# Paged-attention cache loads: keys moved to gpsimd indirect DMAs, values moved to page-sized sync-queue DMAs, with matching index tables and probability transposes

A Trainium2 kernel in raw Bass, reviewed for correctness before it was run.

## The reference

~~~python
import functools
import jax
import jax.numpy as jnp
from jax import lax
import numpy as np
D_MODEL = 1024
BATCH = 1
SEQ = 512
DEPTH = 2
DEC_BATCH = 8
DEC_SEQ = 4
PAST_LEN = 2048
PAGE_SIZE = 128
N_AB = (DEPTH + 1) // 2
N_C = DEPTH // 2
CONV_W = D_MODEL // 2
CONV_K = 3
N_HEADS = 8
NOPE_DIM = 64
ROPE_DIM = 32
V_DIM = 64
KV_RANK = 256
Q_RANK = 384
ROPE_THETA = 10000.0
ATTN_SCALE = (NOPE_DIM + ROPE_DIM) ** -0.5
Q_BLOCK = 128
MIX_WIDTH_AB = CONV_W + N_HEADS * V_DIM
IN_AB = 3 * CONV_W + Q_RANK + KV_RANK + ROPE_DIM
CHUNK = 128
GMLP_WIDTH = D_MODEL
GMLP_GROUPS = 8
GMLP_GROUP_W = GMLP_WIDTH // GMLP_GROUPS
D_FF = 4 * D_MODEL
PLE_DIM = 256
EPS = 1e-6
kernel_name = 'hybrid_conv_mla_gmlp_decoder_step'
def _rms(x, g):
    xf = x.astype(jnp.float32)
    y = xf * lax.rsqrt(jnp.mean(xf * xf, axis=-1, keepdims=True) + EPS)
    return (y * g.astype(jnp.float32)).astype(x.dtype)
def _split_last(z, sizes):
    parts, off = [], 0
    for s in sizes:
        parts.append(z[..., off:off + s])
        off += s
    return parts
def _rope_tables(pos):
    inv = ROPE_THETA ** (-jnp.arange(0, ROPE_DIM, 2, dtype=jnp.float32) / ROPE_DIM)
    ang = pos.astype(jnp.float32)[:, None] * inv[None, :]
    return jnp.cos(ang), jnp.sin(ang)
def _rope(x, cos, sin):
    half = ROPE_DIM // 2
    shape = (1, cos.shape[0]) + (1,) * (x.ndim - 3) + (half,)
    c = cos.reshape(shape)
    s = sin.reshape(shape)
    xf = x.astype(jnp.float32)
    x1, x2 = xf[..., :half], xf[..., half:]
    return jnp.concatenate([x1 * c - x2 * s, x2 * c + x1 * s], axis=-1).astype(x.dtype)
def _mla_attend_causal(q_lat, q_pe, ckv, kpe):
    b, t, h, r = q_lat.shape
    n_blk = t // Q_BLOCK
    qb = q_lat.reshape(b, n_blk, Q_BLOCK, h, r).transpose(1, 0, 2, 3, 4)
    pb = q_pe.reshape(b, n_blk, Q_BLOCK, h, ROPE_DIM).transpose(1, 0, 2, 3, 4)
    kpos = jnp.arange(t)
    def block(args):
        ql, qp, i = args
        s = jnp.einsum('bqhr,bkr->bhqk', ql, ckv) + jnp.einsum('bqhp,bkp->bhqk', qp, kpe)
        qpos = i * Q_BLOCK + jnp.arange(Q_BLOCK)
        s = jnp.where(kpos[None, :] <= qpos[:, None], s.astype(jnp.float32) * ATTN_SCALE, -jnp.inf)
        pr = jax.nn.softmax(s, axis=-1).astype(ckv.dtype)
        return jnp.einsum('bhqk,bkr->bqhr', pr, ckv)
    o = lax.map(block, (qb, pb, jnp.arange(n_blk)))
    return o.transpose(1, 0, 2, 3, 4).reshape(b, t, h, r)
def _mla_attend_paged(q_lat, q_pe, ckv, kpe, pool_ckv, pool_kpe, page_table):
    b, t, h, r = q_lat.shape
    past_c = pool_ckv[page_table]
    past_p = pool_kpe[page_table]
    n_pages, page = past_c.shape[1], past_c.shape[2]
    n_past = n_pages * page
    s_past = (jnp.einsum('bthr,bnsr->bhtns', q_lat, past_c)
              + jnp.einsum('bthp,bnsp->bhtns', q_pe, past_p)).reshape(b, h, t, n_past)
    s_new = jnp.einsum('bthr,bkr->bhtk', q_lat, ckv) + jnp.einsum('bthp,bkp->bhtk', q_pe, kpe)
    causal = jnp.tril(jnp.ones((t, t), dtype=bool))
    s_new = jnp.where(causal, s_new.astype(jnp.float32) * ATTN_SCALE, -jnp.inf)
    s = jnp.concatenate([s_past.astype(jnp.float32) * ATTN_SCALE, s_new], axis=-1)
    pr = jax.nn.softmax(s, axis=-1).astype(ckv.dtype)
    pr_past = pr[..., :n_past].reshape(b, h, t, n_pages, page)
    return (jnp.einsum('bhtns,bnsr->bthr', pr_past, past_c)
            + jnp.einsum('bhtk,bkr->bthr', pr[..., n_past:], ckv))
def _conv_mla_mixer(a, conv_prev, cos, sin, w_in, conv_w, q_norm, w_uq, kv_norm, w_uk, w_uv, w_out, attend):
    b, t, _ = a.shape
    hc, gc, gb, cq, ckv, kpe = _split_last(a @ w_in, (CONV_W, CONV_W, CONV_W, Q_RANK, KV_RANK, ROPE_DIM))
    up = jnp.concatenate([conv_prev, gc * hc], axis=1)
    conv = conv_w[0] * up[:, 0:t]
    for k in range(1, CONV_K):
        conv = conv + conv_w[k] * up[:, k:k + t]
    y_conv = gb * conv
    conv_state = up[:, t:]
    ckv = _rms(ckv, kv_norm)
    kpe = _rope(kpe, cos, sin)
    q = (_rms(cq, q_norm) @ w_uq).reshape(b, t, N_HEADS, NOPE_DIM + ROPE_DIM)
    q_nope = q[..., :NOPE_DIM]
    q_pe = _rope(q[..., NOPE_DIM:], cos, sin)
    q_lat = jnp.einsum('bthn,rhn->bthr', q_nope, w_uk)
    o_lat = attend(q_lat, q_pe, ckv, kpe)
    y_att = jnp.einsum('bthr,rhv->bthv', o_lat, w_uv).reshape(b, t, N_HEADS * V_DIM)
    y = jnp.concatenate([y_conv, y_att], axis=-1) @ w_out
    return y, conv_state, ckv, kpe
def _chunk_gmlp_mixer(a, w_in, v_norm, w_s, b_s, w_out):
    b, t, _ = a.shape
    z = jax.nn.gelu(a @ w_in, approximate=False)
    u = z[..., :GMLP_WIDTH]
    v = _rms(z[..., GMLP_WIDTH:], v_norm)
    n_chunks = -(-t // CHUNK)
    vp = jnp.pad(v, ((0, 0), (0, n_chunks * CHUNK - t), (0, 0)))
    vp = vp.reshape(b, n_chunks, CHUNK, GMLP_GROUPS, GMLP_GROUP_W)
    ws = jnp.where(jnp.tril(jnp.ones((CHUNK, CHUNK), dtype=bool)), w_s, jnp.zeros_like(w_s))
    s = jnp.einsum('gts,bcsgd->bctgd', ws, vp) + b_s.T[None, None, :, :, None]
    s = s.reshape(b, n_chunks * CHUNK, GMLP_WIDTH)[:, :t]
    return (u * s) @ w_out, v
def _sqrelu_mlp(a, w1, w2):
    hid = jnp.maximum(a @ w1, 0)
    return (hid * hid) @ w2
def _trunk(x, p, pos0, conv_prev, attend_fns, prm):
    b, t, _ = x.shape
    cos, sin = _rope_tables(pos0 + jnp.arange(t, dtype=jnp.int32))
    h = x
    conv_out, ckv_out, kpe_out, v_out = [], [], [], []
    for i in range(DEPTH):
        j = i // 2
        a = _rms(h, prm['norm_mix'][i])
        if i % 2 == 0:
            y, cs, ckv, kpe = _conv_mla_mixer(
                a, conv_prev[j], cos, sin, prm['w_in_ab'][j], prm['conv_w'][j], prm['q_norm'][j],
                prm['w_uq'][j], prm['kv_norm'][j], prm['w_uk'][j], prm['w_uv'][j], prm['w_out_ab'][j],
                attend_fns[j])
            conv_out.append(cs)
            ckv_out.append(ckv)
            kpe_out.append(kpe)
        else:
            y, v = _chunk_gmlp_mixer(a, prm['w_in_c'][j], prm['v_norm'][j], prm['w_s'][j],
                                     prm['b_s'][j], prm['w_out_c'][j])
            v_out.append(v)
        h = h + y
        h = h + _sqrelu_mlp(_rms(h, prm['norm_ffn'][i]), prm['w_ff1'][i], prm['w_ff2'][i])
        gate = jax.nn.sigmoid(_rms(h, prm['norm_ple'][i]) @ prm['w_ple_gate'][i])
        h = h + gate * (p[i] @ prm['w_ple'][i])
    return _rms(h, prm['norm_f']), conv_out, ckv_out, kpe_out, v_out
def setup_inputs(seed: int = 0) -> dict:
    key = jax.random.key(seed)
    k = jax.random.split(key, 29)
    f32 = jnp.float32
    def nrm(kk, shape, scale):
        return jax.random.normal(kk, shape, f32) * scale
    def gain(kk, shape):
        return 1.0 + 0.05 * jax.random.normal(kk, shape, f32)
    n_pages = PAST_LEN // PAGE_SIZE
    n_used = DEC_BATCH * n_pages
    n_pool = n_used + n_used // 4
    page_table = jax.random.permutation(k[5], n_pool)[:n_used].reshape(DEC_BATCH, n_pages).astype(jnp.int32)
    return {
        'x_prompt': nrm(k[0], (BATCH, SEQ, D_MODEL), 1.0),
        'x_sample': nrm(k[1], (DEC_BATCH, DEC_SEQ, D_MODEL), 1.0),
        'cache_ckv': nrm(k[2], (N_AB, n_pool, PAGE_SIZE, KV_RANK), 1.0),
        'cache_kpe': nrm(k[3], (N_AB, n_pool, PAGE_SIZE, ROPE_DIM), 1.0),
        'state_conv': nrm(k[4], (N_AB, DEC_BATCH, CONV_K - 1, CONV_W), 1.0),
        'page_table': page_table,
        'p_prompt': nrm(k[6], (DEPTH, BATCH, SEQ, PLE_DIM), 1.0),
        'p_sample': nrm(k[7], (DEPTH, DEC_BATCH, DEC_SEQ, PLE_DIM), 1.0),
        'norm_mix': gain(k[8], (DEPTH, D_MODEL)),
        'w_in_ab': nrm(k[9], (N_AB, D_MODEL, IN_AB), D_MODEL ** -0.5),
        'conv_w': nrm(k[10], (N_AB, CONV_K, CONV_W), CONV_K ** -0.5),
        'q_norm': gain(k[11], (N_AB, Q_RANK)),
        'w_uq': nrm(k[12], (N_AB, Q_RANK, N_HEADS * (NOPE_DIM + ROPE_DIM)), Q_RANK ** -0.5),
        'kv_norm': gain(k[13], (N_AB, KV_RANK)),
        'w_uk': nrm(k[14], (N_AB, KV_RANK, N_HEADS, NOPE_DIM), KV_RANK ** -0.5),
        'w_uv': nrm(k[15], (N_AB, KV_RANK, N_HEADS, V_DIM), KV_RANK ** -0.5),
        'w_out_ab': nrm(k[16], (N_AB, MIX_WIDTH_AB, D_MODEL), MIX_WIDTH_AB ** -0.5),
        'w_in_c': nrm(k[17], (N_C, D_MODEL, 2 * GMLP_WIDTH), D_MODEL ** -0.5),
        'v_norm': gain(k[18], (N_C, GMLP_WIDTH)),
        'w_s': nrm(k[19], (N_C, GMLP_GROUPS, CHUNK, CHUNK), CHUNK ** -0.5),
        'b_s': 1.0 + 0.02 * jax.random.normal(k[20], (N_C, GMLP_GROUPS, CHUNK), f32),
        'w_out_c': nrm(k[21], (N_C, GMLP_WIDTH, D_MODEL), GMLP_WIDTH ** -0.5),
        'norm_ffn': gain(k[22], (DEPTH, D_MODEL)),
        'w_ff1': nrm(k[23], (DEPTH, D_MODEL, D_FF), D_MODEL ** -0.5),
        'w_ff2': nrm(k[24], (DEPTH, D_FF, D_MODEL), D_FF ** -0.5),
        'norm_ple': gain(k[25], (DEPTH, D_MODEL)),
        'w_ple_gate': nrm(k[26], (DEPTH, D_MODEL, D_MODEL), D_MODEL ** -0.5),
        'w_ple': nrm(k[27], (DEPTH, PLE_DIM, D_MODEL), PLE_DIM ** -0.5),
        'norm_f': gain(k[28], (D_MODEL,)),
    }
def reference(x_prompt, x_sample, cache_ckv, cache_kpe, state_conv, page_table, p_prompt, p_sample,
              norm_mix, w_in_ab, conv_w, q_norm, w_uq, kv_norm, w_uk, w_uv, w_out_ab,
              w_in_c, v_norm, w_s, b_s, w_out_c, norm_ffn, w_ff1, w_ff2, norm_ple, w_ple_gate, w_ple, norm_f):
    prm = dict(norm_mix=norm_mix, w_in_ab=w_in_ab, conv_w=conv_w, q_norm=q_norm, w_uq=w_uq,
               kv_norm=kv_norm, w_uk=w_uk, w_uv=w_uv, w_out_ab=w_out_ab, w_in_c=w_in_c,
               v_norm=v_norm, w_s=w_s, b_s=b_s, w_out_c=w_out_c, norm_ffn=norm_ffn, w_ff1=w_ff1,
               w_ff2=w_ff2, norm_ple=norm_ple, w_ple_gate=w_ple_gate, w_ple=w_ple, norm_f=norm_f)
    conv_zero = jnp.zeros((x_prompt.shape[0], CONV_K - 1, CONV_W), x_prompt.dtype)
    y_prompt, conv_p, ckv_p, kpe_p, _ = _trunk(
        x_prompt, p_prompt, 0, [conv_zero] * N_AB, [_mla_attend_causal] * N_AB, prm)
    attend_s = [functools.partial(_mla_attend_paged, pool_ckv=cache_ckv[j], pool_kpe=cache_kpe[j],
                                  page_table=page_table) for j in range(N_AB)]
    y_sample, conv_s, ckv_s, kpe_s, v_s = _trunk(
        x_sample, p_sample, PAST_LEN, [state_conv[j] for j in range(N_AB)], attend_s, prm)
    conv_prompt = jnp.stack(conv_p)
    conv_sample = jnp.stack(conv_s)
    ckv_prompt = jnp.stack(ckv_p)
    kpe_prompt = jnp.stack(kpe_p)
    ckv_sample = jnp.stack(ckv_s)
    kpe_sample = jnp.stack(kpe_s)
    v_sample = jnp.stack(v_s)
    return (y_prompt, y_sample, conv_prompt, conv_sample, ckv_prompt, kpe_prompt, ckv_sample, kpe_sample, v_sample)
_drawn_inputs = setup_inputs
def setup_inputs(seed=0):
    import zlib
    import numpy as np
    out = dict(_drawn_inputs(seed))
    spreads = {}
    factors = {'cache_kpe': 4.731, 'q_norm': 8.0, 'b_s': 23.213, 'norm_ple': 20.516}
    for name, (base, spread) in spreads.items():
        noise = np.random.default_rng([zlib.crc32(name.encode()), seed]).standard_normal(out[name].shape)
        drawn = base * np.exp(spread * noise) if base else spread * noise
        out[name] = jnp.asarray(drawn.astype(out[name].dtype))
    for name, factor in factors.items():
        out[name] = (out[name] * factor).astype(out[name].dtype)
    return out
~~~

## The kernel before

This version passed the check below.

Parts that the change does not touch are left out, as marked.

~~~python
from contextlib import ExitStack
import numpy as np
import concourse.bass as bass
from concourse import mybir
P = 128
D = 1024
KD = D // P
TP, NB, TD = 512, 8, 4
TS = NB * TD
T = TP + TS
TH = T // 2
CW, H, NOPE, ROPE, VD, R, QR = 512, 8, 64, 32, 64, 256, 384
PAGE, NPG, POOL, PAST = 128, 16, 160, 2048
DFF, PLE = 4096, 256
EPS = 1e-6
SCALE = float(NOPE + ROPE) ** -0.5
UNIT = 2048
SLOTS = 4
U_INAB, N_INAB = 0, 9
U_OUTAB = U_INAB + N_INAB
U_FFN = [U_OUTAB + 4, 0]
U_PLE = [U_FFN[0] + 32, 0]
U_INC = U_PLE[0] + 5
U_OUTC = U_INC + 8
U_FFN[1] = U_OUTC + 4
U_PLE[1] = U_FFN[1] + 32
N_UNITS = U_PLE[1] + 5
T_N0 = 0
T_INAB = 1
T_NQ = T_INAB + 18
T_NKV = T_NQ + 1
T_UQ = T_NKV + 1
T_UK = T_UQ + 8
T_UV = T_UK + 4
T_OUTAB = T_UV + 4
T_N1 = T_OUTAB + 8
T_PP = [T_N1 + 1, 0]
T_NP = [T_PP[0] + 8, 0]
T_GATE = [T_NP[0] + 1, 0]
T_N3 = T_GATE[0] + 8
T_INC = T_N3 + 1
T_NV = T_INC + 16
T_SP = T_NV + 1
T_OUTC = T_SP + 16
# ... lines 45 to 48 left out
T_NF = T_GATE[1] + 8
H_OUTAB = 0
H_FFN = [8, 0]
H_GATE = [16, 0]
H_OUTC = 24
H_FFN[1] = 32
H_GATE[1] = 40
NPR = H * 4
ORDER = P1, P3, P2, P6, P5, P7, P4 = range(7)
READ = [P2, P6, P3, P7, P5, P4]
GROUPS = 32
BANKS = 6
# ... lines 61 to 67 left out
def tiles_through(u):
    for first, tile, per in ((U_PLE[1] + 1, T_GATE[1], 2), (U_PLE[1], T_PP[1], 8),
                             (U_OUTC, T_OUTC, 2), (U_INC, T_INC, 2), (U_PLE[0] + 1, T_GATE[0], 2),
                             (U_PLE[0], T_PP[0], 8), (U_OUTAB, T_OUTAB, 2),
                             (U_INAB, T_INAB, 2)):
        if u >= first:
            return tile + per * (u - first + 1)
def build(nc, a):
    F = mybir.dt.float32
    ACT = mybir.ActivationFunctionType
    ALU = mybir.AluOpType
    AX = mybir.AxisListType.X
    ctx = ExitStack()
    with ctx:
        def sb(name, shape, dt=F):
            return ctx.enter_context(nc.sbuf_tensor(name, shape, dt))
        def sem(name):
            return ctx.enter_context(nc.semaphore(name))
        h = sb("h", [P, KD, T])
        A = sb("A", [P, KD, T])
        B = sb("B", [P, KD, T])
        XIN, HID = (A, B), (B, A)
        ring = sb("ring", [P, SLOTS, UNIT])
        rbuf = sb("rbuf", [P, 2, T])
        sq = sb("sq", [P, 2, T])
        ssum = sb("ssum", [P, T])
        rstd = sb("rstd", [P, T])
        stage = sb("stage", [P, 18, T])
        attw = sb("attw", [P, 6400])
        S = sb("S", [P, 10240])
        gains = sb("gains", [P, 84])
        ones = sb("ones", [P, P])
        ident = sb("ident", [P, P])
        masks = sb("masks", [P, 2 * P + 96])
        small = sb("small", [P, 96])
        pt = sb("pt_ids", [1, NB * NPG], mybir.dt.int32)
        vidx = sb("vidx", [P, 2, 64], mybir.dt.int32)
        psum = ctx.enter_context(nc.psum_tensor("psum", [P, 8, 512], F))
        gain = lambda n, k: gains[:, 8 * n + k:8 * n + k + 1]
        qgain = lambda k: gains[:, 64 + k:65 + k]
        kvgain = lambda k: gains[:, 67 + k:68 + k]
        tap = lambda i, c: gains[:, 69 + 4 * i + c:70 + 4 * i + c]
        cmask = masks[:, 0:P]
        smask = masks[:, P:P + 64].rearrange("p (g k) -> p g k", g=2)
        bmask = masks[0:32, P + 64:P + 96]
        tri = masks[:, P + 96:]
        wuq = attw[:, 0:3072].rearrange("p (k m) -> p k m", k=3)
        wuk = attw[:, 3072:4096].rearrange("p (k m) -> p k m", k=2)
        wuv = attw[:, 4096:5120].rearrange("p (k m) -> p k m", k=2)
        wukT = attw[0:64, 0:2048].rearrange("p (h r) -> p h r", h=H)
        wsS = attw[0:32, 0:256].rearrange("p (g t) -> p g t", g=8)
        wsT = attw[:, 256:1280].rearrange("p (g t) -> p g t", g=8)
        bias = attw[:, 1280:2560].rearrange("p (g t) -> p g t", g=8)
        wsM = attw[:, 2560:3584].rearrange("p (g t) -> p g t", g=8)
        wsSM = attw[0:32, 3584:3840].rearrange("p (g t) -> p g t", g=8)
        up = S[:, 0:2248].rearrange("p (c t) -> p c t", c=4)
        UPS = TP + 2
        acc = S[:, 2304:2304 + T]
        ups = lambda c, o, n: up[:, c, UPS:UPS + 48].rearrange("p (b t) -> p b t", b=NB)[:, :, o:o + n]
        tok = lambda x: x.rearrange("p (b t) -> p b t", b=NB)
        kring = S[0:96, 0:4 * 1536].rearrange("p (s b c n) -> p s b c n", s=4, b=4, c=3)
        vring = S[:, 6144:10240].rearrange("p (s b n) -> p s b n", s=2, b=4)
        rope = B
        Q = A
        flat = stage[:, :, :].rearrange("p c t -> p (c t)")
        K = flat[:, 0:4096].rearrange("p (h n) -> p h n", h=H)
        vtok = flat[:, 4096:6144].rearrange("p (i n) -> p i n", i=4)
        ckv_tok = flat[0:32, 6144:6400]
        PW = PAST + 32
        Ps = flat[:, 0:PW]
        PTs = flat[:, PW:PW + 2176].rearrange("p (g r) -> p g r", g=17)
        olat = flat[:, 4256:4256 + 512].rearrange("p (c r) -> p c r", c=2)
# ... lines 140 to 150 left out
        quarter = lambda u, i, j: ring[:, u % SLOTS, :].rearrange("p (c j i m) -> p c j i m", c=4, j=2, i=2)[:, :, j, i, :]
        wsum = lambda g, n: S[:, 2048 * (g % 2):2048 * (g % 2) + 2048].rearrange("p (n c m) -> p n c m", n=4, c=4)[:, n - 1]
        work = lambda n: S[:, 4096 + TH * n:4096 + TH * n + TH]
        p1_of, c11_of, c12_of = (lambda g: work(g % 2)), (lambda g: work(2 + g % 2)), (lambda g: work(4 + g % 2))
        u2, u3, u4, c2 = work(6), work(7), work(8), work(9)
        stage_f = stage[:, :, :].rearrange("p c t -> p (c t)")
        XT = stage_f[:, 0:16 * TH].rearrange("p (n c t) -> p n c t", n=4, c=4)
        HT = stage_f[:, 16 * TH:32 * TH].rearrange("p (n c t) -> p n c t", n=4, c=4)
        bank = lambda g, n: psum[:, (7 * g + n) % BANKS, 0:TH]
        N1, N2 = slice(0, TH), slice(TH, T)
        slot = lambda t: psum[:, 2 * slot_of(t):2 * slot_of(t) + 2, :]
        halves = lambda x: x.rearrange("p (a t) -> p a t", a=2)
        pv = lambda t: slot(t)[:, :, 0:TH]
        w_loaded = [sem(f"w_loaded{i}") for i in range(SLOTS)]
        x_loaded = sem("x_loaded")
        c_loaded = sem("c_loaded")
        attw_loaded = sem("attw_loaded")
        ukT_loaded = sem("ukT_loaded")
        spw_loaded = sem("spw_loaded")
        pemb_loaded = sem("pemb_loaded")
        ids_loaded = sem("ids_loaded")
        vidx_loaded = sem("vidx_loaded")
        k_loaded = [sem(f"k_loaded{i}") for i in range(4)]
        v_loaded = [sem(f"v_loaded{i}") for i in range(2)]
        vidx_step = sem("vidx_step")
        consts = sem("consts")
        psum_full = sem("psum_full")
        psum_free = sem("psum_free")
        x_ready = sem("x_ready")
        sq_ready = sem("sq_ready")
        sum_step = sem("sum_step")
        var_ready = sem("var_ready")
        root_done = sem("root_done")
        rstd_done = sem("rstd_done")
        h_done = sem("h_done")
        hid_ready = sem("hid_ready")
        act_x = sem("act_x")
        dve_x = sem("dve_x")
        conv_done = sem("conv_done")
        sc_full = sem("sc_full")
        pmax = sem("pmax")
        pexp = sem("pexp")
        pnorm = sem("pnorm")
        pt_full = sem("pt_full")
        pt_ready = sem("pt_ready")
        y_full = sem("y_full")
        y_free = sem("y_free")
        ql_full = sem("ql_full")
        ql_ready = sem("ql_ready")
        k_scored = sem("k_scored")
        sc_copied = sem("sc_copied")
        new_full = sem("new_full")
# ... lines 203 to 205 left out
        st_ready = sem("st_ready")
        v_used = sem("v_used")
        o_full = sem("o_full")
        s_inv = sem("s_inv")
# ... lines 210 to 226 left out
        scale_ready = sem("scale_ready")
        stored = sem("stored")
        block = ctx.enter_context(nc.Block())
        @block.sync
        def _(sp):
            sp.dma_start(h[:], a["xT"].rearrange("(k p) t -> p k t", p=P)).then_inc(x_loaded, 16)
            sp.dma_start(gains[:], a["gains"]).then_inc(c_loaded, 16)
            sp.dma_start(ident[:], a["ident"]).then_inc(c_loaded, 16)
            sp.dma_start(masks[:], a["masks"]).then_inc(c_loaded, 16)
            sp.dma_start(rope[:, 4:6, :], a["rope"]).then_inc(c_loaded, 16)
            for c in range(4):
                sp.dma_start(ups(c, 0, 2), a["state"][:, c]).then_inc(c_loaded, 16)
            def unit(u):
                for l in range(2):
                    if U_FFN[l] <= u - SLOTS < U_PLE[l]:
                        sp.wait_ge(prod, done(GROUPS * l + u - SLOTS - U_FFN[l], P4))
                        break
                else:
                    if u >= SLOTS:
                        sp.wait_ge(psum_full, tiles_through(u - SLOTS))
                sp.dma_start(ring[:, u % SLOTS, :], a["weights"][u]).then_inc(w_loaded[u % SLOTS], 16)
            for u in range(4):
                unit(u)
            sp.dma_start(attw[:, 0:5120], a["attw"]).then_inc(attw_loaded, 16)
            sp.dma_start(pt[:], a["page_table"]).then_inc(ids_loaded, 16)
            sp.dma_start(vidx[:], a["vidx"]).then_inc(vidx_loaded, 16)
            for u in range(4, U_OUTAB + 4):
                unit(u)
            sp.wait_ge(dve_x, 4)
            sp.dma_start(a["ckvT"].rearrange("(k p) t -> p k t", p=P), stage[:, 15:17, :]).then_inc(stored, 16)
            sp.wait_ge(conv_done, 1)
            sp.dma_start(a["kpeT"], ssum[64:96, :]).then_inc(stored, 16)
            sp.dma_start(a["convp"], up[:, :, TP:TP + 2]).then_inc(stored, 16)
            for c in range(4):
                sp.dma_start(a["convs"][:, c], ups(c, 4, 2)).then_inc(stored, 16)
            sp.wait_ge(psum_full, T_UK)
            sp.dma_start(wukT, a["wukT"]).then_inc(ukT_loaded, 16)
            sp.wait_ge(stored, 112)
            sp.wait_ge(ids_loaded, 16)
            for s in range(32):
                if s >= 4:
                    sp.wait_ge(k_scored, s // 2 - 1)
                _, pages = nc.values_load_multi_w_load_instructions(pt[0:1, 4 * s:4 * s + 4], engines=[sp.engine],
                                                                    min_val=0, max_val=POOL - 1)
                for bb in range(4):
                    sp.dma_start(kring[:, s % 4, bb, :, :].rearrange("p c n -> p (c n)"),
                                 a["keys"][bass.ds(pages[bb], 1), :, :].rearrange("o p n -> (o p) n"))\
                      .then_inc(k_loaded[s % 4], 16)
            for u in range(U_FFN[0], U_PLE[0]):
                unit(u)
            sp.dma_start(pemb[:], a["pemb"][0]).then_inc(pemb_loaded, 16)
            for u in range(U_PLE[0], U_FFN[1]):
                unit(u)
                if u == U_INC:
                    sp.wait_ge(psum_full, T_NP[0])
                    sp.dma_start(wsS, a["wsS"]).then_inc(spw_loaded, 16)
                    sp.dma_start(wsT, a["wsT"]).then_inc(spw_loaded, 16)
                    sp.dma_start(attw[:, 1280:2560], a["bias"].to_broadcast([P, 1280])).then_inc(spw_loaded, 16)
            sp.wait_ge(dve_x, 5)
            sp.dma_start(a["vT"].rearrange("(k p) t -> p k t", p=P), v[:, :, TP:T]).then_inc(stored, 16)
            for u in range(U_FFN[1], U_PLE[1]):
                unit(u)
            sp.wait_ge(stored, 128)
            sp.dma_start(pemb[:], a["pemb"][1]).then_inc(pemb_loaded, 16)
            for u in range(U_PLE[1], N_UNITS):
                unit(u)
            for m in range(KD):
                sp.wait_ge(dve_x, 6 + m)
                sp.dma_start(a["yT"][m * P:(m + 1) * P, :], A[:, m, :]).then_inc(stored, 16)
            sp.wait_ge(stored, 128 + 16 * KD)
        @block.gpsimd
        def _(pool):
            pool.memset(ones[:], 1.0).then_inc(consts, 1)
            pool.memset(up[:, :, 0:2], 0.0).then_inc(consts, 1)
            pool.wait_ge(vidx_loaded, 16)
            pool.tensor_scalar(vidx[:, 0, :], vidx[:, 0, :], 64, None, ALU.mult).then_inc(vidx_step, 1)
            pool.wait_ge(vidx_step, 1)
            pool.tensor_tensor(vidx[:, 0, :], vidx[:, 0, :], vidx[:, 1, :], ALU.add).then_inc(vidx_step, 1)
            pool.wait_ge(vidx_step, 2)
            rows = a["rows"].rearrange("o (i t) r -> (o i) (t r)", t=2)
            for s in range(16):
                if s >= 2:
                    pool.wait_ge(v_used, s - 1)
                for bb in range(4):
                    pool.indirect_dma_start(
                        vring[:, s % 2, bb, :], None, rows,
                        bass.IndirectOffsetOnAxis(ap=vidx[:, 0, 4 * s + bb:4 * s + bb + 1], axis=0))\
                        .then_inc(v_loaded[s % 2], 16)
        @block.tensor
        def _(pe):
            def free(t):
                if t >= 4:
                    pe.wait_ge(psum_free, t - 3)
            def ones_tile(t, chunks):
                free(t)
                for n, c in enumerate(chunks):
                    for i in range(2):
                        last = pe.matmul(slot(t)[:, i, 0:TH], ones[:], c[:, TH * i:TH * i + TH],
                                         start=n == 0, stop=n == len(chunks) - 1)
                last.then_inc(psum_full, 1)
            def tile(t, lhs, x, ks, x_sem=None, x_base=0, q=None, q_tiles=0, q_x=0):
                if q is None:
                    free(t)
                else:
                    pe.wait_ge(psum_free, q * q_tiles + (t - 3))
                for k in range(ks):
                    if x_sem is not None:
                        pe.wait_ge(x_sem, x_base + k + 1 if q is None or not q_x else q * q_x + (x_base + k + 1))
                    for i in range(2):
# ... lines 336 to 340 left out
            def unit_tiles(u, t, n, x, x_sem, x_base, q=None, q_x=0):
# ... lines 342 to 346 left out
                for j in range(n):
                    tile(t + j, lambda k: w[:, k, j * P:(j + 1) * P], x, KD, x_sem, x_base, q, 16, q_x)
            def product(g, n, lhs, x, x_sem, x_at):
                if 7 * g + n >= BANKS:
# ... lines 351 to 370 left out
            def ffn(l):
                pe.wait_ge(psum_free, T_PP[l] - 1)
                for q in range(4):
                    for j in range(4):
                        g = GROUPS * l + 8 * q + j
                        group(g, U_FFN[l] + 8 * q + j, XIN[l], XT, (x_ready, lambda c: 8 * (1 + 3 * l) + 2 * c + 2),
                              None, lambda c, n: None, xt_ready, lambda c: 4 * l + c + 1)
                        if q == 0 and j == 0:
                            pe.wait_ge(sum_step, 8 * (2 + 3 * l))
                            ones_tile(T_PP[l] - 1, [ssum[:, :]])
# ... lines 381 to 388 left out
            def ple(l):
# ... lines 390 to 393 left out
                for m in range(8):
                    if m == 1:
                        banks_read(GROUPS * (l + 1) - 1, READ.index(P4))
                    tile(T_PP[l] + m, lambda k: w[:, k, m * P:(m + 1) * P], pemb, 2)
                pe.wait_ge(sum_step, 8 * (3 + 3 * l))
                ones_tile(T_NP[l], [ssum[:, :]])
# ... lines 400 to 411 left out
            for m in range(8):
                tile(T_UQ + m, lambda k: wuq[:, k, m * P:(m + 1) * P], stage[:, 12:15, :], 3)
            for m in range(4):
                t = T_UK + m
# ... lines 416 to 429 left out
            for n in range(NPR + 2):
                if n < NPR:
                    hd, i = divmod(n, 4)
                    if n >= 3:
                        pe.wait_ge(pexp, n - 2)
                    pe.matmul(psum[:, n % 3, 0:(i + 1) * P], Q[0:96, hd, i * P:(i + 1) * P],
                              K[0:96, hd, 0:(i + 1) * P], start=True, stop=True).then_inc(sc_full, 1)
                if n >= 2:
# ... lines 438 to 442 left out
                    for j in range(i + 1):
                        last = pe.transpose(psum[:, 3 + m % 2, j * P:(j + 1) * P],
                                            Pp[:, m % 2, j * P:(j + 1) * P], ident[:])
                    last.then_inc(pt_full, 1)
                    pe.wait_ge(pt_ready, m + 1)
                    if m >= 2:
                        pe.wait_ge(y_free, m - 1)
                    yb = psum[64 * (hd % 2):64 * (hd % 2) + 64, 5 + m % 2, 0:P]
                    for j in range(i + 1):
                        last = pe.matmul(yb, vtok[:, j, hd * VD:(hd + 1) * VD],
# ... lines 453 to 456 left out
            for hd in range(H):
                for c in range(3):
                    n = 96 if c < 2 else 64
                    last = pe.matmul(psum[0:n, c, hd * 32:(hd + 1) * 32], wukT[:, hd, 96 * c:96 * c + n],
                                     Q[0:64, hd, TP:T], start=True, stop=True)
            for c in range(2):
                last = pe.transpose(psum[0:32, 7, c * P:(c + 1) * P], stage[:, 15 + c, TP:T], ident[:])
            last.then_inc(ql_full, 1)
            pe.wait_ge(ql_ready, 2)
            def score_pair(m):
                g, r = divmod(m // 2, 4)
                if m % 2 == 0 and r:
                    pe.wait_ge(sc_copied, 4 * g + r)
                for s in (2 * m, 2 * m + 1):
                    pe.wait_ge(k_loaded[s % 4], 64 * (s // 4 + 1))
                for c in range(3):
                    for bb in range(4):
                        last = pe.matmul(psum[32 * bb:32 * bb + 32, 4, 256 * (m % 2):256 * (m % 2) + 256],
                                         qx[:, c, P * g + 32 * bb:P * g + 32 * bb + 32],
                                         kring[:, 2 * (m % 2):2 * (m % 2) + 2, bb, c, :],
                                         start=c == 0, stop=c == 2)
                last.then_inc(k_scored, 1)
            def score_new(g):
                pe.wait_ge(sc_copied, 4 * g + 4)
                for c in range(3):
                    last = pe.matmul(psum[:, 4, 0:32], qx[:, c, P * g:P * g + P], knew[:, c, :],
                                     start=c == 0, stop=c == 2)
                last.then_inc(new_full, 1)
            def turn(g, n):
                m = 5 * g + n
                pe.wait_ge(s_exp, m + 1)
                if n >= 2:
                    pe.wait_ge(st_ready, m - 1)
                if n < 4:
                    for j in range(4):
                        first = 512 * n + 256 * (j // 2) + j % 2
                        last = pe.transpose(psum[:, 4 + n % 2, j * P:(j + 1) * P], Ps[:, first:first + 255:2], ident[:])
                else:
                    last = pe.transpose(psum[0:32, 4, 0:P], Ps[:, PAST:PW], ident[:])
                last.then_inc(st_full, 1)
            def values_pair(g, r):
                s = 8 * g + r
                pe.wait_ge(v_loaded[s % 2], 64 * (s // 2 + 1))
                if r == 0:
                    pe.wait_ge(st_ready, 5 * g + 5)
                for t in range(2):
                    for bb in range(4):
                        last = pe.matmul(psum[32 * bb:32 * bb + 32, 5, 0:R], PTs[:, 2 * r + t, 32 * bb:32 * bb + 32],
                                         vring[:, s % 2, bb, R * t:R * t + R], start=r == 0 and t == 0, stop=False)
                last.then_inc(v_used, 1)
            def values_new(g):
                for bb in range(4):
                    last = pe.matmul(psum[32 * bb:32 * bb + 32, 5, 0:R], PTs[0:32, 16, 32 * bb:32 * bb + 32],
                                     ckv_tok, start=False, stop=True)
                last.then_inc(o_full, 1)
            def turn_out(g):
                pe.wait_ge(oT_ready, g + 1)
                for c in range(2):
                    last = pe.transpose(psum[:, 5, c * P:(c + 1) * P], oT[:, c * P:(c + 1) * P], ident[:])
                last.then_inc(ot_full, 1)
            for m in range(8):
# ... lines 518 to 534 left out
            pe.wait_ge(ol_ready, 2)
            ol = olat.rearrange("p c (b h t) -> p c b h t", b=NB, h=H)
            for hd in range(H):
                for c in range(2):
                    last = pe.matmul(psum[64 * (hd % 2):64 * (hd % 2) + 64, 7, 32 * (hd // 2):32 * (hd // 2) + 32],
                                     wuv[:, c, hd * VD:(hd + 1) * VD], ol[:, c, :, hd, :],
                                     start=c == 0, stop=c == 1)
# ... lines 542 to 554 left out
            for g in range(8):
                t = T_SP + 2 * g
                free(t)
                for i in range(4):
                    pe.transpose(slot(t)[:, 0, i * P:(i + 1) * P], v[:, g, i * P:(i + 1) * P], ident[:])
                pe.transpose(slot(t)[0:32, 1, 0:P], v[:, g, TP:T], ident[:]).then_inc(psum_full, 1)
                t += 1
                pe.wait_ge(psum_free, t)
# ... lines 563 to 575 left out
        def _(act):
# ... lines 577 to 605 left out
            def hidden(l):
                for q in range(4):
# ... lines 608 to 610 left out
                    for j in range(4):
                        copy_p1(GROUPS * l + 8 * q + 4 + j)
                        if q == 3 and j:
                            norm_chunk(2 + 3 * l, H_FFN[l], XIN[l], 2 * j - 2)
                            norm_chunk(2 + 3 * l, H_FFN[l], XIN[l], 2 * j - 1)
# ... lines 616 to 651 left out
            for g in range(2):
                if g:
                    act.wait_ge(st_full, 5)
                for r in range(4):
                    act.wait_ge(k_scored, 2 * (4 * g + r) + 2)
                    act.activation(Ps[:, 512 * r:512 * r + 512], psum[:, 4, :], ACT.Copy).then_inc(sc_copied, 1)
                if g:
                    act.wait_ge(o_full, 1)
                    act.wait_ge(s_inv, 1)
                    act.activation(oT, psum[:, 5, 0:R], ACT.Copy, scale=stat(0, 10)).then_inc(oT_ready, 1)
                act.wait_ge(s_max, g + 1)
                for n in range(5):
# ... lines 664 to 667 left out
            act.wait_ge(s_inv, 2)
            act.activation(oT, psum[:, 5, 0:R], ACT.Copy, scale=stat(1, 10)).then_inc(oT_ready, 1)
            norm_in(1, H_OUTAB, T_NKV + 1, XIN[0])
            hidden(0)
# ... lines 672 to 689 left out
        def _(dve):
# ... lines 691 to 697 left out
            def sum_sq(n, m):
                dve.wait_ge(sq_ready, 8 * n + m + 1)
                if m:
                    dve.wait_ge(sum_step, 8 * n + m)
                    dve.tensor_tensor(ssum[:], ssum[:], sq[:, m % 2, :], ALU.add).then_inc(sum_step, 1)
                else:
                    dve.tensor_copy(ssum[:], sq[:, 0, :]).then_inc(sum_step, 1)
            def norm_root(n, t, x, width):
                full(t)
                dve.tensor_scalar(halves(x), pv(t), 1.0 / width, EPS, ALU.mult, ALU.add).then_inc(var_ready, 1)
                dve.wait_ge(var_ready, n + 1)
                dve.nop().then_inc(psum_free, 1)
# ... lines 710 to 779 left out
            def up_group(l, g, f, j, mid=None):
                X = HID[l]
# ... lines 782 to 791 left out
            def down_group(l, g, j):
                def add(m, half, x):
                    link(dve.tensor_tensor(x, x, rstd[:, half], ALU.mult))
                    link(dve.tensor_tensor(h[:, m, half], h[:, m, half], x, ALU.add))
                combine(g, c11_of(g), c12_of(g), lambda: add(2 * j, N1, c11_of(g)), lambda: add(2 * j, N2, c12_of(g)),
                        lambda: add(2 * j + 1, N2, c2), lambda: add(2 * j + 1, N1, c2))
            def scale(l):
                t = T_PP[l] - 1
                full(t)
                dve.tensor_scalar(halves(rstd[:]), pv(t), 1.0 / D, EPS, ALU.mult, ALU.add).then_inc(scale_ready, 1)
                dve.wait_ge(scale_ready, 2 * l + 1)
                dve.nop().then_inc(psum_free, 1)
# ... lines 804 to 820 left out
            def ple(l, n_root, n):
# ... lines 822 to 825 left out
                for m in range(9):
# ... lines 827 to 831 left out
                    if m:
# ... lines 833 to 835 left out
                        link(dve.tensor_tensor(pp[:, k, :], pp[:, k, :], rbuf[:, k % 2, :], ALU.mult))
                        dve.tensor_tensor(h[:, k, :], h[:, k, :], pp[:, k, :], ALU.add).then_inc(h_done, 1)
                        if k:
                            sum_sq(n, k - 1)
# ... lines 840 to 901 left out
            for n in range(NPR + 3):
# ... lines 903 to 919 left out
                if n >= 3:
# ... lines 921 to 923 left out
                    dve.wait_ge(y_full, m + 1)
                    dve.tensor_copy(B[r, 4 + hd // 2, i * P:(i + 1) * P], psum[r, 5 + m % 2, 0:P]).then_inc(y_free, 1)
            dve.wait_ge(ql_full, 1)
            re = lambda x: x.rearrange("p (b h t) -> p b h t", b=NB, h=H)
# ... lines 928 to 942 left out
            def turned(g, n):
# ... lines 944 to 947 left out
                if n < 4:
                    dve.tensor_copy(PTs[:, 4 * n:4 * n + 4, :],
                                    psum[:, 4 + n % 2, :].rearrange("p (a n) -> p a n", a=4)).then_inc(st_ready, 1)
                else:
                    dve.tensor_copy(PTs[0:32, 16, :], psum[0:32, 4, 0:P]).then_inc(st_ready, 1)
            def out_turned(g):
                dve.wait_ge(ot_full, g + 1)
                dve.tensor_copy(olat[:, :, P * g:P * g + P], psum[:, 5, 0:R].rearrange("p (c r) -> p c r", c=2))\
                   .then_inc(ol_ready, 1)
            for g in range(2):
                for r in range(4):
                    dve.wait_ge(sc_copied, 4 * g + r + 1)
                    link(dve.tensor_reduce(stat(g, r), Ps[:, 512 * r:512 * r + 512], AX, ALU.max))
                dve.wait_ge(new_full, g + 1)
                link(dve.scalar_tensor_tensor(Ps[:, PAST:PW], psum[:, 4, 0:32], SCALE, smask[:, g, :],
                                              ALU.mult, ALU.add))
                link(dve.tensor_reduce(stat(g, 4), Ps[:, PAST:PW], AX, ALU.max))
                link(dve.tensor_reduce(stat(g, 5), stat(g, 0, 4), AX, ALU.max))
                link(dve.tensor_scalar(stat(g, 6), stat(g, 5), SCALE, stat(g, 4), ALU.mult, ALU.max))
# ... lines 967 to 972 left out
                dve.wait_ge(s_exp, 5 * g + 5)
                link(dve.tensor_reduce(stat(g, 9), stat(g, 11, 5), AX, ALU.add))
                dve.reciprocal(stat(g, 10), stat(g, 9)).then_inc(s_inv, 1)
            out_turned(1)
            dve.wait_ge(sy_full, 1)
            dve.tensor_copy(B[:, 4:8, TP:T], psum[:, 7, 0:128].rearrange("p (c r) -> p c r", c=4)).then_inc(sy_ready, 1)
            dve.wait_ge(stored, 112)
            weight_sums(0, 0)
            weight_sums(0, 1)
# ... lines 982 to 999 left out
            for g in range(8):
# ... lines 1001 to 1010 left out
                for i in range(4):
                    link(dve.tensor_tensor(rbuf[:, 0, i * P:(i + 1) * P], slot(t)[:, 0, i * P:(i + 1) * P], b4,
                                           ALU.add))
                link(dve.tensor_tensor(rbuf[:, 0, TP:T], slot(t)[:, 1, 0:32], bias[:, g, P:P + 32], ALU.add))
                link(dve.tensor_tensor(HID[1][:, g, :], rbuf[:, 0, :], u, ALU.mult))
                dve.nop().then_inc(psum_free, 1)
            dve.wait_ge(stored, 128)
            weight_sums(GROUPS, 0)
            weight_sums(GROUPS, 1)
# ... lines 1020 to 1026 left out
OUTS = {"yT": (D, T), "ckvT": (R, T), "kpeT": (ROPE, T), "convp": (P, 4, 2), "convs": (P, 4, NB, 2), "vT": (D, TS)}
def lay_out(i):
    n = {k: np.asarray(v) for k, v in i.items()}
    f = np.float32
    def chunks(w, k):
        return w.reshape(k, P, -1).transpose(1, 0, 2).reshape(P, -1)
    def units(w):
        return [chunks(w[:, c:c + 256], KD) for c in range(0, w.shape[1], 256)]
    win = n["w_in_ab"][0]
    swap = lambda w: w.reshape(w.shape[0], -1, 2, ROPE // 2)[:, :, ::-1, :].reshape(w.shape)
    pe = win[:, -ROPE:]
    win = np.concatenate([win, swap(pe), np.zeros((D, N_INAB * 256 - win.shape[1] - ROPE), f)], 1)
    w = units(win) + units(n["w_out_ab"][0])
    def ffn_ple(l):
# ... lines 1041 to 1044 left out
    w += ffn_ple(0) + units(n["w_in_c"][0]) + units(n["w_out_c"][0]) + ffn_ple(1)
    uq = n["w_uq"][0].reshape(QR, H, NOPE + ROPE)
    uqp = uq[:, :, NOPE:].reshape(QR, H * ROPE)
    sw = swap(uqp)
    uq = np.concatenate([uq[:, :, :NOPE].reshape(QR, -1), uqp[:, :P], sw[:, :P], uqp[:, P:], sw[:, P:]], 1)
    uk = n["w_uk"][0]
    cols = lambda g, k: g.reshape(k, P).T
    gains = np.zeros((P, 84), f)
    for j, g in enumerate([n["norm_mix"][0], n["norm_ffn"][0], n["norm_ple"][0], n["norm_mix"][1],
                           n["norm_ffn"][1], n["norm_ple"][1], n["norm_f"], n["v_norm"][0]]):
# ... lines 1055 to 1057 left out
    for t in range(3):
        gains[:, 69 + 4 * t:73 + 4 * t] = cols(n["conv_w"][0][t], 4)
    masks = np.zeros((P, 2 * P + 96), f)
    r = np.arange(P)
    masks[:, :P] = np.where(r[None, :] <= r[:, None], 0, -3e38)
    tk = np.arange(TS)
    for g in range(2):
        ok = (tk[None, :] // TD == 4 * g + r[:, None] // 32) & (tk[None, :] % TD <= r[:, None] % TD)
        masks[:, P + 32 * g:P + 32 * g + 32] = np.where(ok, 0, -3e38)
    masks[:32, P + 64:P + 96] = (tk[None, :] // TD == tk[:, None] // TD) & (tk[None, :] >= tk[:, None])
    masks[:, P + 96:] = r[None, :] >= r[:, None]
    pos = np.concatenate([np.arange(TP), PAST + np.tile(np.arange(TD), NB)]).astype(f)
    inv = (f(10000.0) ** (-np.arange(0, ROPE, 2, dtype=f) / f(ROPE))).astype(f)
    ang = (pos[None, :] * inv[np.arange(P) % 16][:, None]).astype(f)
    sign = np.where(np.arange(P) % 32 < 16, -1, 1).astype(f)[:, None]
    rope = np.stack([np.cos(ang), sign * np.sin(ang)], 1).astype(f)
    tokens = lambda p, s: np.concatenate([p.reshape(TP, -1), s.reshape(TS, -1)], 0).T
    pool = n["cache_ckv"][0]
    ids = n["page_table"].reshape(2, 4, NPG).transpose(0, 2, 1)
    ws = n["w_s"][0]
    out = {
        "xT": tokens(n["x_prompt"], n["x_sample"]),
        "gains": gains, "ident": np.eye(P, dtype=f), "masks": masks, "rope": rope,
        "state": n["state_conv"][0].transpose(2, 0, 1).reshape(4, P, NB, 2).transpose(1, 0, 2, 3),
        "weights": np.stack(w),
        "attw": np.concatenate([chunks(uq, 3), chunks(uk.reshape(R, -1), 2), chunks(n["w_uv"][0].reshape(R, -1), 2)], 1),
        "wukT": uk.transpose(2, 1, 0).reshape(NOPE, -1),
        "page_table": ids.reshape(1, -1),
        "vidx": np.stack([np.concatenate([np.repeat(ids.reshape(16, 2, 4)[:, j].reshape(1, -1), 64, 0) for j in range(2)], 0),
                          np.tile(r[:, None] % 64, (1, 64)).astype(np.int32)], 1),
        "keys": np.concatenate([pool, n["cache_kpe"][0]], 2).transpose(0, 2, 1).reshape(POOL, 3, 96, PAGE)
                  .transpose(0, 2, 1, 3).reshape(POOL, 96, 3 * PAGE),
        "rows": pool,
        "pemb": np.stack([chunks(tokens(n["p_prompt"][l], n["p_sample"][l]), 2) for l in range(2)]),
        "wsS": np.tile(ws[:, :TD, :TD].transpose(2, 0, 1), (NB, 1, NB)),
        "wsT": ws.transpose(2, 0, 1),
        "bias": np.concatenate([n["b_s"][0], np.tile(n["b_s"][0][:, :TD], (1, NB))], 1).reshape(1, -1),
    }
    return {k: np.ascontiguousarray(x) for k, x in out.items()}
def kernel(**inputs):
    import concourse.bacc as bacc
    from concourse.bass_utils import run_bass_kernel_spmd
    arrays = lay_out(inputs)
    nc = bacc.Bacc("TRN2", target_bir_lowering=False, num_devices=1)
    aps = {k: nc.dram_tensor(f"in_{k}", x.shape, mybir.dt.from_np(x.dtype), kind="ExternalInput").ap()
           for k, x in arrays.items()}
    for k, shape in OUTS.items():
        aps[k] = nc.dram_tensor(f"out_{k}", shape, mybir.dt.float32, kind="ExternalOutput").ap()
    build(nc, aps)
    r = run_bass_kernel_spmd(nc, [{f"in_{k}": x for k, x in arrays.items()}], core_ids=[0]).results[0]
    got = {k: np.asarray(r[f"out_{k}"]) for k in OUTS}
    y, c, kp, v = got["yT"].T, got["ckvT"].T, got["kpeT"].T, got["vT"].T
    conv = lambda x, b: x.reshape(P, 4, b, 2).transpose(2, 3, 1, 0).reshape(1, b, 2, CW)
    return (y[:TP].reshape(1, TP, D), y[TP:].reshape(NB, TD, D), conv(got["convp"], 1), conv(got["convs"], NB),
            c[:TP].reshape(1, 1, TP, R), kp[:TP].reshape(1, 1, TP, ROPE), c[TP:].reshape(1, NB, TD, R),
            kp[TP:].reshape(1, NB, TD, ROPE), v.reshape(1, NB, TD, D))
~~~

## The change

The change swaps the queues that fetch the paged cache. Keys now arrive through gpsimd indirect DMAs, using a 96-partition index `kidx` built as page * 96 + partition. Values arrive one page at a time through direct DMAs on the sync queue, addressed by page ids loaded into registers. Each value page then has its 128 tokens on the 128 partitions, so the probability transposes can read contiguous columns of `Ps` instead of stride-2 slices.

~~~diff
--- before.py
+++ after.py
@@ -100,9 +100,9 @@
         ident = sb("ident", [P, P])
         masks = sb("masks", [P, 2 * P + 96])
         small = sb("small", [P, 96])
         pt = sb("pt_ids", [1, NB * NPG], mybir.dt.int32)
-        vidx = sb("vidx", [P, 2, 64], mybir.dt.int32)
+        kidx = sb("kidx", [96, 2, NB * NPG], mybir.dt.int32)
         psum = ctx.enter_context(nc.psum_tensor("psum", [P, 8, 512], F))
         gain = lambda n, k: gains[:, 8 * n + k:8 * n + k + 1]
         qgain = lambda k: gains[:, 64 + k:65 + k]
         kvgain = lambda k: gains[:, 67 + k:68 + k]
@@ -168,12 +168,12 @@
         ukT_loaded = sem("ukT_loaded")
         spw_loaded = sem("spw_loaded")
         pemb_loaded = sem("pemb_loaded")
         ids_loaded = sem("ids_loaded")
-        vidx_loaded = sem("vidx_loaded")
+        kidx_loaded = sem("kidx_loaded")
         k_loaded = [sem(f"k_loaded{i}") for i in range(4)]
         v_loaded = [sem(f"v_loaded{i}") for i in range(2)]
-        vidx_step = sem("vidx_step")
+        kidx_step = sem("kidx_step")
         consts = sem("consts")
         psum_full = sem("psum_full")
         psum_free = sem("psum_free")
         x_ready = sem("x_ready")
@@ -248,9 +248,9 @@
             for u in range(4):
                 unit(u)
             sp.dma_start(attw[:, 0:5120], a["attw"]).then_inc(attw_loaded, 16)
             sp.dma_start(pt[:], a["page_table"]).then_inc(ids_loaded, 16)
-            sp.dma_start(vidx[:], a["vidx"]).then_inc(vidx_loaded, 16)
+            sp.dma_start(kidx[:], a["kidx"]).then_inc(kidx_loaded, 16)
             for u in range(4, U_OUTAB + 4):
                 unit(u)
             sp.wait_ge(dve_x, 4)
             sp.dma_start(a["ckvT"].rearrange("(k p) t -> p k t", p=P), stage[:, 15:17, :]).then_inc(stored, 16)
@@ -260,19 +260,18 @@
             for c in range(4):
                 sp.dma_start(a["convs"][:, c], ups(c, 4, 2)).then_inc(stored, 16)
             sp.wait_ge(psum_full, T_UK)
             sp.dma_start(wukT, a["wukT"]).then_inc(ukT_loaded, 16)
-            sp.wait_ge(stored, 112)
             sp.wait_ge(ids_loaded, 16)
             for s in range(32):
-                if s >= 4:
-                    sp.wait_ge(k_scored, s // 2 - 1)
+                if s >= 4 and s % 2 == 0:
+                    sp.wait_ge(v_used, s // 2 - 1)
                 _, pages = nc.values_load_multi_w_load_instructions(pt[0:1, 4 * s:4 * s + 4], engines=[sp.engine],
                                                                     min_val=0, max_val=POOL - 1)
                 for bb in range(4):
-                    sp.dma_start(kring[:, s % 4, bb, :, :].rearrange("p c n -> p (c n)"),
-                                 a["keys"][bass.ds(pages[bb], 1), :, :].rearrange("o p n -> (o p) n"))\
-                      .then_inc(k_loaded[s % 4], 16)
+                    sp.dma_start(vring[:, s // 2 % 2, bb, R * (s % 2):R * (s % 2) + R],
+                                 a["rows"][bass.ds(pages[bb], 1), :, :].rearrange("o p r -> (o p) r"))\
+                      .then_inc(v_loaded[s // 2 % 2], 16)
             for u in range(U_FFN[0], U_PLE[0]):
                 unit(u)
             sp.dma_start(pemb[:], a["pemb"][0]).then_inc(pemb_loaded, 16)
             for u in range(U_PLE[0], U_FFN[1]):
@@ -297,22 +296,23 @@
         @block.gpsimd
         def _(pool):
             pool.memset(ones[:], 1.0).then_inc(consts, 1)
             pool.memset(up[:, :, 0:2], 0.0).then_inc(consts, 1)
-            pool.wait_ge(vidx_loaded, 16)
-            pool.tensor_scalar(vidx[:, 0, :], vidx[:, 0, :], 64, None, ALU.mult).then_inc(vidx_step, 1)
-            pool.wait_ge(vidx_step, 1)
-            pool.tensor_tensor(vidx[:, 0, :], vidx[:, 0, :], vidx[:, 1, :], ALU.add).then_inc(vidx_step, 1)
-            pool.wait_ge(vidx_step, 2)
-            rows = a["rows"].rearrange("o (i t) r -> (o i) (t r)", t=2)
-            for s in range(16):
-                if s >= 2:
-                    pool.wait_ge(v_used, s - 1)
+            pool.wait_ge(kidx_loaded, 16)
+            pool.tensor_scalar(kidx[:, 0, :], kidx[:, 0, :], 96, None, ALU.mult).then_inc(kidx_step, 1)
+            pool.wait_ge(kidx_step, 1)
+            pool.tensor_tensor(kidx[:, 0, :], kidx[:, 0, :], kidx[:, 1, :], ALU.add).then_inc(kidx_step, 1)
+            pool.wait_ge(kidx_step, 2)
+            pool.wait_ge(stored, 112)
+            keys = a["keys"].rearrange("o p n -> (o p) n")
+            for s in range(32):
+                if s >= 4 and s % 2 == 0:
+                    pool.wait_ge(k_scored, s // 2 - 1)
                 for bb in range(4):
                     pool.indirect_dma_start(
-                        vring[:, s % 2, bb, :], None, rows,
-                        bass.IndirectOffsetOnAxis(ap=vidx[:, 0, 4 * s + bb:4 * s + bb + 1], axis=0))\
-                        .then_inc(v_loaded[s % 2], 16)
+                        kring[:, s % 4, bb, :, :].rearrange("p c n -> p (c n)"), None, keys,
+                        bass.IndirectOffsetOnAxis(ap=kidx[:, 0, 4 * s + bb:4 * s + bb + 1], axis=0))\
+                        .then_inc(k_loaded[s % 4], 16)
         @block.tensor
         def _(pe):
             def free(t):
                 if t >= 4:
@@ -488,10 +488,10 @@
                 if n >= 2:
                     pe.wait_ge(st_ready, m - 1)
                 if n < 4:
                     for j in range(4):
-                        first = 512 * n + 256 * (j // 2) + j % 2
-                        last = pe.transpose(psum[:, 4 + n % 2, j * P:(j + 1) * P], Ps[:, first:first + 255:2], ident[:])
+                        page = Ps[:, P * (4 * n + j):P * (4 * n + j) + P]
+                        last = pe.transpose(psum[:, 4 + n % 2, j * P:(j + 1) * P], page, ident[:])
                 else:
                     last = pe.transpose(psum[0:32, 4, 0:P], Ps[:, PAST:PW], ident[:])
                 last.then_inc(st_full, 1)
             def values_pair(g, r):
@@ -1082,10 +1082,10 @@
         "weights": np.stack(w),
         "attw": np.concatenate([chunks(uq, 3), chunks(uk.reshape(R, -1), 2), chunks(n["w_uv"][0].reshape(R, -1), 2)], 1),
         "wukT": uk.transpose(2, 1, 0).reshape(NOPE, -1),
         "page_table": ids.reshape(1, -1),
-        "vidx": np.stack([np.concatenate([np.repeat(ids.reshape(16, 2, 4)[:, j].reshape(1, -1), 64, 0) for j in range(2)], 0),
-                          np.tile(r[:, None] % 64, (1, 64)).astype(np.int32)], 1),
+        "kidx": np.stack([np.repeat(ids.reshape(1, -1), 96, 0),
+                          np.tile(r[:96, None], (1, NB * NPG)).astype(np.int32)], 1),
         "keys": np.concatenate([pool, n["cache_kpe"][0]], 2).transpose(0, 2, 1).reshape(POOL, 3, 96, PAGE)
                   .transpose(0, 2, 1, 3).reshape(POOL, 96, 3 * PAGE),
         "rows": pool,
         "pemb": np.stack([chunks(tokens(n["p_prompt"][l], n["p_sample"][l]), 2) for l in range(2)]),
~~~

## The check

The check is the build for the chip, then a run in the instruction-level simulator with its race detector on. The run must end, and the outputs must be finite and agree with the reference within bounds. The ways it can end:

A. it passes
B. a data race: two accesses to the same memory (SBUF, PSUM or DRAM) that nothing orders, a PSUM bank conflict among them
C. a semaphore race: a wait that different increments can meet, or an increment or clear that is not ordered with a wait and can change what the wait sees
D. deadlock or hang: instructions wait on each other for ever, whether the build finds the cycle, the simulator stops, or the run times out
E. NaN or inf turns up in an output or on the way
F. wrong values: finite, but they differ from the reference by more than the check allows
G. a read of memory that was never written or still holds another tile's data, or an access out of bounds
H. the build refuses the kernel: no space, an operand or instruction that the hardware rules do not allow, or a check of the builder such as low-precision accumulation
I. the chip stops the program with an error

## The review, before the run

**Value ring, least trusted.** The sync queue writes `vring[:, s // 2 % 2, bb, R * (s % 2):...]` and PE reads it in `values_pair`. The only edge from load to read is `v_loaded`.

In the old code a pair of pages was four indirect DMAs, one per `bb`, each filling 512 columns. That was 4 * 16 = 64 per pair, and the wait was `pe.wait_ge(v_loaded[s % 2], 64 * (s // 2 + 1))`.

In the new code a pair is two trips of the page loop with four DMAs each. All of them increment `v_loaded[s // 2 % 2]`, so a pair adds 2 * 4 * 16 = 128. No hunk touches the body of `values_pair`, so the threshold stays at 64 per pair where 128 is needed.

- Pair 0 waits for `v_loaded[0]` >= 64. Eight DMAs with no waits among them feed that semaphore, so any four completions can meet the wait. The matmuls then read all eight destinations: four `bb`, with t = 0 and 1.
- Pair 1 has the same fault on `v_loaded[1]`.
- Pair 2 waits for `v_loaded[0]` >= 128, which pair 0's loads alone reach. Nothing orders its reads behind the second fill of slot 0. PE may read pair 0's pages again, or read while the sync DMAs overwrite them.
- Pair 14 waits for 512 where 1024 is required.

The Trainium skill's "DMA: Bandwidth & Descriptors" page says that DMAs in flight on one semaphore can fill each other's count, and that sharing a queue does not order their completion. FIFO issue on sync therefore does not repair this.

**Reuse of the value ring.** `if s >= 4 and s % 2 == 0: sp.wait_ge(v_used, s // 2 - 1)` makes pair p wait for p-1 finished pairs, so pair p-2 is done. The count is right in this direction, though a premature read also advances `v_used` early.

**Key ring.** Column s adds 4 * 16 = 64 to `k_loaded[s % 4]`, and `score_pair` waits for 64 * (s // 4 + 1). The refill waits for `k_scored` >= s // 2 - 1 at even s, which covers both slots of the pair. Safe.

**Key ring over `up` and `acc`.** `pool.wait_ge(stored, 112)` covers seven stores: ckvT, kpeT, convp and four convs. Those issued from `up` follow sync's wait on `conv_done`, so the first key load is ordered behind them. The next store on `stored` is vT, which comes after attention. Safe on the lines shown.

**Value region at first load.** The old version filled it near the start without waiting on other users of `S`. Loading it later adds no conflict in the shown code.

**Indices.** `ids` flattens as 64g + 4n + bb, which equals 4s + bb for s = 16g + n. `kidx` is [96, 2, 128], and its largest row is 159 * 96 + 95 = 15359, in bounds for 160 * 96 rows and exact in fp32. The semaphore waits between the two pool index operations are kept.

**Layout.** Score columns are page * 128 + token. The new transpose of `Ps[:, P * (4 * n + j):...]` puts page 4n+j into `PTs` slice 4n+j. `values_pair` multiplies `PTs[:, 2 * r + t]` with column block t of pair 8g + r, which is page 2r+t. The layouts agree.

**Space.** `kidx` takes 1024 bytes per partition against 512 for `vidx`. The listed tensors come to about 208,464 bytes, below about 212,800.

**Deadlock.** The sync loop stalls on `v_used` before the FFN weights, but the `w_out_ab` units are issued earlier. Key loads no longer stand in the sync queue. No cycle is visible, and the bad wait is too low rather than too high.

**How it shows.** The wait precedes the reads, and different sets of the eight increments can satisfy it, so a semaphore race is the likely first report. If the detector treats one queue's completions as ordered, the t = 1 matmuls of pair 0 are reported instead as a data race on `vring`. Stale values would be the symptom without a detector.

Chances: A 3%, B 36%, C 53%, D 1%, E 0.5%, F 4%, G 1%, H 1%, I 0.5%.

Forecast: C

## The result

The version failed with a semaphore race.

~~~text
SemaphoreRace: PE (I-3620) waits for semaphore $116 v_loaded0 >= 64, which can be met by SP (I-139) (incremented it to 16), SP (I-144) (incremented it to 32), SP (I-149) (incremented it to 48), SP (I-154) (incremented it to 64) and also by SP (I-196) (incremented it to 80), SP (I-201) (incremented it to 96), SP (I-206) (incremented it to 112), SP (I-211) (incremented it to 128): on hardware the wait may pass after either.
~~~

## The repair

A later version passed the same check. Against the failing version:

~~~diff
--- before.py
+++ after.py
@@ -490,19 +490,19 @@
                 if n < 4:
                     for j in range(4):
                         page = Ps[:, P * (4 * n + j):P * (4 * n + j) + P]
                         last = pe.transpose(psum[:, 4 + n % 2, j * P:(j + 1) * P], page, ident[:])
                 else:
                     last = pe.transpose(psum[0:32, 4, 0:P], Ps[:, PAST:PW], ident[:])
                 last.then_inc(st_full, 1)
             def values_pair(g, r):
                 s = 8 * g + r
-                pe.wait_ge(v_loaded[s % 2], 64 * (s // 2 + 1))
+                pe.wait_ge(v_loaded[s % 2], 128 * (s // 2 + 1))
                 if r == 0:
                     pe.wait_ge(st_ready, 5 * g + 5)
                 for t in range(2):
                     for bb in range(4):
                         last = pe.matmul(psum[32 * bb:32 * bb + 32, 5, 0:R], PTs[:, 2 * r + t, 32 * bb:32 * bb + 32],
                                          vring[:, s % 2, bb, R * t:R * t + R], start=r == 0 and t == 0, stop=False)
                 last.then_inc(v_used, 1)
             def values_new(g):
                 for bb in range(4):
~~~

## Why

**The fault.** The change doubled the number of value loads that feed one ring slot and left the reader's threshold as it was.

Before the change, each trip of the gpsimd loop filled one slot with four indirect DMAs. They ended in `.then_inc(v_loaded[s % 2], 16)`, which is 4 * 16 = 64 per pair of pages. `values_pair` waits with `pe.wait_ge(v_loaded[s % 2], 64 * (s // 2 + 1))`, so the two agreed.

After the change, the sync queue loads one page per DMA. The loop variable counts pages per batch group, and the semaphore is chosen by pair: `.then_inc(v_loaded[s // 2 % 2], 16)`. Trips s = 0 and s = 1 both select index 0, so slot 0 receives 2 * 4 * 16 = 128 before it is complete. `values_pair` still asks for 64.

**How the message arises.** A threshold of 64 comes from `64 * (s // 2 + 1)` only when s is 0 or 1. The name `v_loaded0` requires `s % 2` to be 0. The reported wait is therefore pair 0, with g = 0 and r = 0.

The eight increments in the message match the first two trips. I-139, I-144, I-149 and I-154 bring the count from 16 to 64, which is s = 0. I-196, I-201, I-206 and I-211 bring it from 80 to 128, which is s = 1. The next trip on this semaphore, s = 4, is held by `sp.wait_ge(v_used, s // 2 - 1)`, which there demands 1.

Between the s = 0 and s = 1 loads the sync loop has no wait on a semaphore, because the guard is `if s >= 4 and s % 2 == 0`. All eight DMAs can be in flight together. Any of them may supply the count of 64, and the checker says so: "the wait may pass after either".

Later pairs are also wrong by arithmetic. Pair 2 waits for 128 on slot 0, which pair 0's loads alone reach. Pair 14 waits for 512 where 1024 has been posted once its pages are in. The run stopped at pair 0, so these were not reported.

**The repair.** One line changes: `pe.wait_ge(v_loaded[s % 2], 128 * (s // 2 + 1))`. Pair 0 now needs all eight increments, so no subset can meet the wait.

The generations stay apart as well. The s = 4 loads wait for `v_used` to reach 1. That increment follows pair 0's matmuls, which follow its wait for 128. No increment of the second fill can therefore count towards the first threshold. Slot 1 follows the same argument with `v_used` at 2. At the end each semaphore has received 16 trips * 64 = 1024, which is the last threshold, 128 * 8, on both slots.

This is a cure and does not merely silence the checker. The full count is what shows that both pages of all four batches are in `vring` before PE reads them.

**What is not involved.** The `kidx` table, the gpsimd key loads, the moved `stored` wait and the contiguous transposes of `Ps` are identical in the failing version and in the later one that passed.

**Not settled.** The evidence does not show whether the detector would also have reported a data race on `vring`, or what the outputs of the failing version would have been.

## On a chip

Yes, it could do harm: PE could multiply by `vring` bytes that have not landed, and from pair 2 on it could use the previous pages in the slot, giving wrong sample outputs with no error. This rests on the code's counts and on the Trainium skill's page "DMA: Bandwidth & Descriptors", which states that DMAs in flight on one semaphore can fill each other's count and reports stale data from that on trn2. No chip run is shown.

## The review in hindsight

The review named the cause and the class. The deciding step was to count both sides of `v_loaded` over the new loop: "so a pair adds 2 * 4 * 16 = 128" against a threshold that "stays at 64 per pair where 128 is needed". It took the threshold from `values_pair`, whose body no hunk touches, so the comparison had to reach outside the diff.

The second good step was to refuse the sync queue's issue order as a rescue, since completions on one queue are not ordered. The message agrees with this: all eight increments come from SP and are still treated as alternatives.

It preferred C to B because the wait stands before the reads and different increments can satisfy it, which is what the tool reported. Its clearances of the key ring, indices, layout and space agree with the later version passing after a one-line change. No real flaw is visible.

## What to carry to other kernels

When a change alters how many DMAs fill a buffer, or moves the loads to another queue or loop, recount the increments per fill and compare them with every wait on that semaphore, including waits in functions the diff leaves alone. A threshold that is too low does not hang; it lets a subset of the loads in flight, or an earlier fill, meet the wait. Issue from one queue does not fix which completions come first, so the wait must need the full count of the fill, the next fill counted on that semaphore must be held at least until this fill has landed in full, and a fill that reuses the buffer must be held until the compute reads of it have finished.
